# A change to a kernel

A Trainium2 kernel in Tile. Each change is traced through the code before it is run; then its result is given, and at the end why.

## The inputs

From the reference program:

~~~python
D_MODEL = 1024
BATCH = 1
SEQ = 256
DEPTH = 1
PLE_DIM = 256
EPS = 1e-6
SSD_HEADS = 16
SSD_HEAD_DIM = 64
SSD_INNER = SSD_HEADS * SSD_HEAD_DIM
SSD_GROUPS = 2
SSD_STATE = 64
SSD_CONV = 4
SSD_CHUNK = 128
SSD_CONV_CH = SSD_INNER + 2 * SSD_GROUPS * SSD_STATE
ATT_HEADS = 16
ATT_HEAD_DIM = 64
ATT_INNER = ATT_HEADS * ATT_HEAD_DIM
MOBA_BLOCK = 256
MOBA_TOPK = 3
MOBA_QCHUNK = 16
ROPE_THETA = 10000.0
IN_SPLITS = (SSD_INNER, SSD_CONV_CH, SSD_HEADS, ATT_INNER, ATT_INNER, ATT_INNER, D_MODEL, D_MODEL)
IN_WIDTH = 7440
N_GROUPS = 4
EXPERTS_PER_GROUP = 8
TOPK_IN_GROUP = 2
D_EXPERT = 256
HY_WIDTH = 512
HY_ORDER = 2
SHORT_CONV = 3
FILTER_EMB = 33
FILTER_HIDDEN = 64
DECAY_TARGET = 1e-2
FAST_DECAY = 0.3
SLOW_DECAY = 1.5
MIN_DECAY = math.log(DECAY_TARGET) / SLOW_DECAY
MAX_DECAY = math.log(DECAY_TARGET) / FAST_DECAY
MLA_HEADS = 8
QK_NOPE = 64
QK_ROPE = 32
QK_DIM = QK_NOPE + QK_ROPE
V_DIM = 64
Q_LORA = 384
KV_LORA = 256
ATTN_WIDTH = MLA_HEADS * V_DIM
def setup_inputs(seed=0):
    out = dict(first_inputs(seed))
    for name, value in second_inputs(seed + 1).items():
        if name != "x":
            out[name + "_2"] = value
    return out
def setup_inputs(seed=0):
    import zlib
    import numpy as np
    out = dict(_drawn_inputs(seed))
    spreads = {}
    factors = {'b_router_group': 8.0,
     'b_router_expert': 3.567,
     'ple_norm_w': 6.897,
     'g_norm_2': 8.0,
     'b_gate_2': 8.0,
     'b_short_2': 8.0,
     'b_f1_2': 8.0,
     'freq_1_2': 8.0,
     'b_f2_2': 8.0,
     'freq_2_2': 8.0,
     'hy_bias_2': 3.079,
     'g_cq_2': 64.0,
     'g_ckv_2': 64.0,
     'g_qn_2': 64.0,
     'g_kn_2': 64.0}
    for name, (base, spread) in spreads.items():
        noise = np.random.default_rng([zlib.crc32(name.encode()), seed]).standard_normal(out[name].shape)
        drawn = base * np.exp(spread * noise) if base else spread * noise
        out[name] = __import__('jax').numpy.asarray(drawn.astype(out[name].dtype))
    for name, factor in factors.items():
        out[name] = (out[name] * factor).astype(out[name].dtype)
    return out
~~~

## The kernel

This version passes the check below. Parts that the changes do not touch are left out, as marked.

~~~python
import math
from contextlib import ExitStack, nullcontext
import numpy as np
import concourse.bass as bass
import concourse.tile as tile
from concourse import mybir
from concourse._compat import with_exitstack
F32 = mybir.dt.float32
F32R = mybir.dt.float32r
BF16 = mybir.dt.bfloat16
I32 = mybir.dt.int32
AF = mybir.ActivationFunctionType
OP = mybir.AluOpType
AX = mybir.AxisListType
PSUM = bass.MemoryType.PSUM
P = 128
NT = 2
T = 256
D = 1024
KD = 8
# ... lines 21 to 23 left out
NQ = 8
# ... lines 25 to 34 left out
NHA = 3
YB = 9
PLO = "ao0B ao1A gh2A gh2B ho1A ho1B hy1B hy2A hy2B hy4B hy5B low0A low1A low2A pg0A pg0B pg1B uq0B uq1A wo1A wo1B wo3A za0A za0B za1A za1B"
# ... lines 38 to 43 left out
WQ = {(1, 0, 0): 10}
PHI = ""
# ... lines 46 to 51 left out
NHC = 4
# ... lines 53 to 96 left out
        self.tiles, self.n = tiles, n
# ... lines 98 to 106 left out
def tile_two_blocks(ctx: ExitStack, tc: tile.TileContext, a: dict, tap=None, upto="all"):
    nc = tc.nc
    V, S, G, PE, SP = nc.vector, nc.scalar, nc.gpsimd, nc.tensor, nc.sync
    SH = G
    tap = tap or (lambda name, ap: None)
    def pool(stack, name, bufs=1, **k):
# ... lines 113 to 115 left out
    ring = pool(ctx, "ring", NR)
    ps = pool(ctx, "ps", 1, space=PSUM)
    def mm(out, lhsT, rhs, start, stop, **k):
        return PE.matmul(out=out, lhsT=lhsT, rhs=rhs, start=start, stop=stop, **k)
    def hp(tag):
        return tc.high_priority(HPD[tag]) if tag in HPD else nullcontext()
    def follow(i):
        return tc.keep_in_program_order(i)
    def act(out, in_, func, **k):
        return S.activation(out=out, in_=in_, func=func, **k)
    def tt(out, in0, in1, op):
        return V.tensor_tensor(out=out, in0=in0, in1=in1, op=op)
# ... lines 128 to 133 left out
        return V.scalar_tensor_tensor(out=out, in0=in0, scalar=s, in1=in1, op0=op0, op1=op1)
    def gs(out, in0, s1, op0, s2, op1):
        return G.tensor_scalar(out=out, in0=in0, scalar1=s1, scalar2=s2, op0=op0, op1=op1)
    def psum(tag, shape, name):
        tag = PTG.get(name, tag)
        return ps.tile(shape, F32, tag=tag, bufs={"mm": 2, "sc": 4, "tr": 2}[tag], name=name)
    xpool = pool(ctx, "xpool")
    x_t = xpool.tile([P, NT, D], F32, tag="x", name="x_t")
# ... lines 142 to 145 left out
    ident = cst[:, 0:128]
# ... lines 147 to 160 left out
    ones = const.tile([P, P], F32, name="ones")
# ... lines 162 to 166 left out
    def to_split(src, hi, lo):
        act(hi, src, AF.Copy)
        tt(lo, src, hi.bitcast(F32), OP.subtract)
    class Split:
        def __init__(self, hl, srcs, kt, n, load=None, pool_lo=(), pool_hi=(), first=False):
            self.kp = min(kt, max(1, HW // n))
            self.parts = []
            for i, k in enumerate(range(0, kt, self.kp)):
# ... lines 175 to 180 left out
                hi = hl.tile([P, m, n], F32R, tag="wsh", name="wsh")
                lo = hl.tile([P, m, n], F32R, tag="wsl", name="wsl")
# ... lines 183 to 194 left out
        def hi(self, k, c0, c1):
            return self.parts[k // self.kp][0][:, k % self.kp, c0:c1]
        def lo(self, k, c0, c1):
# ... lines 198 to 224 left out
    def tm_tile(out, w, x, t, c0, c1, kn=KD, ks=None):
        xh, xl = x
        tsl = slice(t * P, (t + 1) * P)
        for k in ks or range(kn):
            wh, wl = w.hi(k, c0, c1), w.lo(k, c0, c1)
            for i, (l, r) in enumerate(((xh, wh), (xh, wl), (xl, wh))):
                mm(out, l[:, k, tsl], r, k + i == 0, k == kn - 1 and i == 2)
    def tm_halves(out, w, x, halves=(0, 1)):
        for n in halves:
            for t in range(NT):
                for k in range(4 * n, 4 * n + 4):
                    wh, wl = w.hi(k, 0, T), w.lo(k, 0, T)
                    for i, (l, r) in enumerate(((x[0], wh), (x[0], wl), (x[1], wh))):
                        mm(out[:, t, :], l[:, k, t * P : (t + 1) * P], r, k + t + i == 0, k == KD - 1 and t == 1 and i == 2,
                           skip_group_check=True)
    def tm_pair(out, w, x, c0, c1, late=(6, 7)):
        xh, xl = x
        order = [[k for k in range(KD) if k not in late], list(late)]
        for n, ks in enumerate(order):
# ... lines 244 to 269 left out
    def transposed_pair(src, wname, hi, lo, k, tag="tr"):
# ... lines 271 to 278 left out
    def transposed(src, wname, hi, lo, tag="tr"):
# ... lines 280 to 287 left out
        V.tensor_reduce(out=ss, in_=parts, axis=AX.X, op=OP.add)
# ... lines 289 to 299 left out
    def eload(i, after=None):
# ... lines 301 to 311 left out
    def quad_weights(q):
        while len(loaded) < 24 * q + 24:
            loaded.append(eload(len(loaded)))
        w = loaded[24 * q : 24 * q + 24]
        return w[:16], w[16:]
    with ExitStack() as pa:
        hl = pool(pa, "ahl", NHA)
# ... lines 319 to 335 left out
        ones_b = ones.bitcast(BF16)[:, 0:P]
# ... lines 337 to 341 left out
        for i in range(2):
            v0.append(ring.tile([P, 4, 260], F32, tag="w", name="w"))
# ... lines 344 to 349 left out
        for t in range(NT):
            xs = [x_t[:, t, hf * 512 : hf * 512 + 512] for hf in range(2)]
# ... lines 352 to 398 left out
        for j in range(5):
            p = proj(h, "pxbc")
            with hp(f"cv{j}"):
# ... lines 402 to 404 left out
                for c in range(2):
# ... lines 406 to 410 left out
                    th = s1("th")
# ... lines 412 to 416 left out
            if j == 0:
# ... lines 418 to 428 left out
                ang, args = s2("ang")[:, 0, :], s2("args")
# ... lines 430 to 447 left out
        follow(V.tensor_copy(id_b, ident))
        msl_b = mid.tile([P, 2, P], BF16, name="msl_b")
        V.tensor_copy(msl_b, mask_sl.rearrange("p (o l) -> p o l", o=1).broadcast_to([P, 2, P]))
# ... lines 451 to 453 left out
        with hp("dt"):
            tt(dtr.rearrange("p t (a b) -> p t a b", a=4), vdt[:, :, :, 256:260],
               rc("dt_bias").rearrange("p (o a b) -> p o a b", o=1, a=4).broadcast_to([P, NT, 4, 4]), OP.add)
# ... lines 457 to 471 left out
            stt(da, dt, -1.0, ae.rearrange("p (o h) -> p o h", o=1).broadcast_to([P, NT, 16]), OP.mult, OP.mult)
        xdt = b8("xdt", [P, NT, D])
        for t in range(NT):
            for k in range(0, KD, 4):
                p = psum("tr", [P, 4, P], "pxt")
                for j in range(4):
                    PE.transpose(p[:, j, :], xf[:, k + j, t * P : (t + 1) * P], ident)
                with hp("xd"):
                    tt(xdt[:, t, k * P : (k + 4) * P].rearrange("p (h d) -> p h d", d=64),
                       p.rearrange("p j (e d) -> p (j e) d", d=64),
                       dt[:, t, 2 * k : 2 * k + 8].rearrange("p (h o) -> p h o", o=1).broadcast_to([P, 8, 64]),
                       OP.mult)
        cb = mid.tile([P, 2, 3, P], F32, name="cb")
        for g in range(2):
            p = psum("tr", [P, 3, P], "pcb")
# ... lines 487 to 490 left out
            act(cb[:, g, :, :], p, AF.Copy)
# ... lines 492 to 497 left out
        def z_chunk(j):
            p = proj(h, "pz")
            with hp(f"z{j}"):
                th = s2("thz")
                act(th, p, AF.Tanh, scale=0.5)
                stt(zs[:, 2 * j : 2 * j + 2, :], th, 1.0, p, OP.add, OP.mult)
        def ssd_group(j):
            g = j // 2
            L = mid.tile([P, 4, 3, P], F32, tag="t6", name="L", bufs=2)
            for hq in range(2):
                r = psum("sc", [P, 2, NT, P], "pr")
                mm(r[:, :, 0, :], id_b, msl_b, True, False, skip_group_check=True)
                for e in range(2):
                    hd = 4 * j + 2 * hq + e
                    mm(r[:, e], hsel[0:48, hd : hd + 1].broadcast_to([48, P]), arow[0:48], False, False,
                       skip_group_check=True)
# ... lines 514 to 518 left out
                mm(r[:, :, 1, :], id_b, msl_b, False, True, skip_group_check=True)
# ... lines 520 to 522 left out
            for hq in range(2):
                i = 2 * j + hq
                with hp(f"lc{j}"):
                    Lf = L[:, 2 * hq : 2 * hq + 2].rearrange("p h b l -> p h (b l)")
                    tt(Lf, Lf, cb[:, g, :, :].rearrange("p (o b) l -> p o (b l)", o=1).broadcast_to([P, 2, 3 * P]), OP.mult)
                py = psum("tr", [P, T], "py")
                for e in range(2):
                    e4 = 2 * hq + e
                    hd = 4 * j + e4
                    o = py[64 * e : 64 * e + 64, :]
                    mm(o, xdt[:, 0, hd * 64 : hd * 64 + 64], L[:, e4, 0:2, :], True, False)
                    mm(o[:, P:], xdt[:, 1, hd * 64 : hd * 64 + 64], L[:, e4, 2, :], False, True)
                with hp(f"ye{j}"):
                    yt = s1("yt")
                    stt(yt, xf[:, i, :], vc("d_skip", i), py, OP.mult, OP.add)
                    stt(zs[:, i, :], yt, 0.5, zs[:, i, :], OP.mult, OP.mult)
        y = lt("yh", "yh"), lt("yl", "yl")
        def ssd_norm(g):
            sl = slice(4 * g, 4 * g + 4)
            with hp(f"sq{g}"):
                sq = mid.tile([P, 4, T], F32, tag="t6", name="sq", bufs=2)
                act(sq, zs[:, sl, :], AF.Square)
                sqs = s1("sqs")
                V.tensor_reduce(out=sqs, in_=sq.rearrange("p i l -> p l i"), axis=AX.X, op=OP.add)
            p = psum("tr", [P, 2], "pss")
            for t in range(NT):
                mm(p[:, t : t + 1], sqs[:, t * P : (t + 1) * P], ones[:, 0:1], True, True)
            with hp(f"rr{g}"):
# ... lines 551 to 554 left out
                for t in range(NT):
                    ts(dg[:, t, :], ident, rr[:, t : t + 1], OP.mult)
            rs = psum("tr", [P, T], "prs")
            mm(rs, ones, dg.rearrange("p t l -> p (t l)"), True, True)
            with hp(f"yn{g}"):
                for i in range(4 * g, 4 * g + 4):
                    stt(zs[:, i, :], zs[:, i, :], vc("ssd_norm_w", i), rs, OP.mult, OP.mult)
                    to_split(zs[:, i, :], y[0][:, i, :], y[1][:, i, :])
        at = lt("ath", "ath"), lt("atl", "atl")
        def attn_group(i, q, k, steps):
            pss = [psum("sc", [P, 3, P], f"psc{e}") for e in range(4)]
            for t in range(NT):
                for e in range(4):
                    r = slice(64 * (e // 2), 64 * (e // 2) + 64)
# ... lines 569 to 593 left out
            for hq in range(2):
                po = psum("tr", [P, T], "po")
                pts = []
                for e in range(2):
                    ptp = psum("sc", [P, 3, P], "ptp")
                    for b in range(3):
                        PE.transpose(ptp[:, b, :], pt[:, 2 * hq + e, b, :], ident)
                    pT = rope_p.tile([P, 3, P], F32, tag="pT", name="pT", bufs=2)
                    with hp(f"pT{i}"):
                        if e == 0:
                            act(pT, ptp, AF.Copy)
                        else:
                            V.tensor_copy(pT, ptp)
                    pts.append(pT)
                for e in range(2):
                    hs = slice(64 * (2 * hq + e), 64 * (2 * hq + e) + 64)
# ... lines 610 to 613 left out
                with hp(f"as{i}"):
                    to_split(po, at[0][:, r, :], at[1][:, r, :])
        def rope(p, tag):
            A, Bm = s2("rA"), s2("rB")
            tt(A, p, cos_t.rearrange("p (o l) -> p o l", o=1).broadcast_to([P, 2, T]), OP.mult)
            tt(Bm, p, sin_t.rearrange("p (o l) -> p o l", o=1).broadcast_to([P, 2, T]), OP.mult)
            r = rope_p.tile([P, 2, T], F32, tag="uq", name=tag + "r", bufs=2)
            tt(r, A[:, 0:1, :].broadcast_to([P, 2, T]), Bm[:, 1:2, :].broadcast_to([P, 2, T]), OP.subtract)
# ... lines 622 to 625 left out
        def prefetch(n, after=None):
            for _ in range(min(n, NE9 + 3 * NE2 + NK + NE3 - len(loaded))):
                loaded.append(eload(len(loaded), after))
# ... lines 629 to 634 left out
        def gate_then(p):
            tg = late.tile([P, 2, T], F32, tag="tg", name="tg", bufs=2)
            act(tg, p, AF.Tanh, scale=0.5)
            gates.append(tg)
        advance(proj_steps(h, "pq", q_then), 99)
        pac = psum("tr", [P, 2, 32], "pac")
        follow(mm(pac[:, 0, :], tri, da.rearrange("p t h -> p (t h)"), True, True))
        mm(pac[:, 1, 0:16], ones, da[:, 0, :], True, True)
# ... lines 643 to 646 left out
        pat = psum("tr", [P, NT, P], "pat")
# ... lines 648 to 650 left out
        act(arow[0:48], pat[0:48], AF.Copy)
        tt(arow[32:48], pat[32:48], arow[32:48].bitcast(F32), OP.subtract)
        hsel = small.tile([P, 16], F32R, name="hsel")
        follow(V.tensor_copy(hsel[0:32], ident[0:32, 0:16]))
        follow(V.tensor_copy(hsel[32:48], ident[32:48, 32:48]))
# ... lines 656 to 658 left out
        for i in range(4):
# ... lines 660 to 663 left out
            for o in ORD[i]:
# ... lines 665 to 668 left out
                else:
                    attn_group(i, q, k, proj_steps(h, "pq", q_then) if i < 3 else proj_steps(h, "pg", gate_then))
# ... lines 671 to 679 left out
        def gate():
            if not gates:
                gate_then(proj(h, "pg"))
            return gates.pop()
# ... lines 684 to 692 left out
        for j in range(4):
            sl = slice(2 * j, 2 * j + 2)
# ... lines 695 to 699 left out
            with hp(f"so{j}"):
                stt(tg, tg, 1.0, p, OP.add, OP.mult)
                tt(m1[:, sl, :], m1[:, sl, :], tg, OP.add)
                to_split(m1[:, sl, :], m[0][:, sl, :], m[1][:, sl, :])
# ... lines 704 to 707 left out
        def x1_chunk(j):
            sl = slice(j * T, (j + 1) * T)
            p = psum("tr", [P, 2, T], "pxm")
            for i in range(2):
                for t in range(NT):
                    k = 2 * j + i
                    PE.transpose(p[:, i, t * P : (t + 1) * P], x_t[:, t, k * P : (k + 1) * P], ident)
            act(xj[:, 0, :], x_t[:, 0, sl], AF.Square, accum_out=ssx[:, 0, j : j + 1])
            V.tensor_tensor_reduce(xj[:, 1, :], x_t[:, 1, sl], x_t[:, 1, sl], 1.0, 0.0, OP.mult, OP.add,
                                   ssx[:, 1, j : j + 1])
            hw = late.tile([P, 2, T], F32, tag="tg", bufs=2, name="hw")
            for i in range(2):
                k = 2 * j + i
                ts(hw[:, i, :], p[:, i, :], vc("moe_norm_w", k), OP.mult)
                for t in range(NT):
                    mm(plg[:, t, :], hw[:, i, t * P : (t + 1) * P], wr[:, k, :], k == 0 and t == 0, k == KD - 1,
                       skip_group_check=True)
        for j in range(4):
# ... lines 726 to 729 left out
                tm_halves(p, w, m, (n,))
                if n == 0 and j > 0:
                    with hp(f"xc{j}"):
                        x1_chunk(j - 1)
            sl = slice(j * T, (j + 1) * T)
            with hp(f"xo{j}"):
                for t in range(NT):
                    stt(x_t[:, t, sl], p[:, t, :], 0.5, x_t[:, t, sl], OP.mult, OP.add)
        x1_chunk(3)
        tap("x1", x_t)
    if upto == "A":
        return
    with ExitStack() as pm:
        erp["er1"] = er1 = pool(pm, "er1", NE1)
        mo = pool(pm, "mo")
# ... lines 745 to 767 stand in the diff
        for t in R:
            stt(lg[:, t, :], plg[:, t, :], rstd[:, t : t + 1], rc("b_router"), OP.mult, OP.add)
        for t in R:
            V.tensor_reduce(out=gm[:, t], in_=lg[:, t, 0:4], axis=AX.X, op=OP.max)
        for t in R:
            stt(gq[:, t], lg[:, t, 0:4], gm[:, t], desc4, OP.is_equal, OP.mult)
        for t in R:
            V.tensor_reduce(out=gqm[:, t], in_=gq[:, t], axis=AX.X, op=OP.max)
        for t in R:
            ts(goh[:, t, :, 0], gq[:, t], gqm[:, t], OP.is_equal)
        for t in R:
            tt(pr[:, t], lg[:, t, 4:36].rearrange("p (g e) -> p g e", g=4), bc(goh[:, t], 8), OP.mult)
        for t in R:
            V.tensor_reduce(out=es[:, t], in_=pr[:, t].rearrange("p g e -> p e g"), axis=AX.X, op=OP.add)
        es_o = [es[:, t].rearrange("p (o e) -> p o e", o=1).broadcast_to([P, 8, 8]) for t in R]
        es_i = [bc(es[:, t].rearrange("p (e o) -> p e o", o=1), 8) for t in R]
        for t in R:
            tt(eq[:, t], es_o[t], es_i[t], OP.is_equal)
        for t in R:
            tt(beat[:, t, :, 0:8], es_o[t], es_i[t], OP.is_gt)
        for t in R:
            tt(beat[:, t, :, 8:16], eq[:, t], low8, OP.mult)
# ... lines 790 to 793 left out
        for t in R:
            tt(asg[:, t], bc(goh[:, t], 8), a8[:, t].broadcast_to([P, 4, 8]), OP.mult)
        keep_warm(W1)
        prk = psum("tr", [P, 3, 32], "prk")
        mm(prk[:, 0, :], stri_b, asgf[:, 0, :], True, True)
        mm(prk[:, 1, :], stri_b, asgf[:, 1, :], True, False)
        mm(prk[:, 1, :], ones_b, asgf[:, 0, :], False, True)
        mm(prk[:, 2, :], ones_b, asgf[:, 0, :], True, False)
        mm(prk[:, 2, :], ones_b, asgf[:, 1, :], False, True)
        pos = st("pos", 32)
        stt(pos, prk[:, 0:2, :], 1.0, asgf, OP.add, OP.mult)
        ohs = {}
        def make_oh(q):
            es_ = slice(4 * q, 4 * q + 4)
            oh = mo.tile([P, NT, 4, CAP], F32, tag="oh", bufs=2, name="oh")
            for t in range(NT):
                tt(oh[:, t], bc(pos[:, t, es_].rearrange("p (e o) -> p e o", o=1), CAP),
                   iota1.rearrange("p (o s) -> p o s", o=1).broadcast_to([P, 4, CAP]), OP.is_equal)
            ohs[q] = oh.rearrange("p t e s -> p t (e s)")
        cnt = mo.tile([P, 1], F32, name="cnt")
        cnti = mo.tile([P, 1], I32, name="cnti")
        comb = st("comb", NQ, 5)
        comb4 = comb[:, :, :, 0:4]
        def combine_weights():
            gd, gw, ex, w1, w2 = st("gd", 4), st("gw", 1), st("ex", 1), st("w1", 1), st("w2", 1)
            tt(gd, lg[:, :, 0:4], bc(gm, 4), OP.subtract)
            act(gd, gd, AF.Exp)
            V.tensor_reduce(out=gw, in_=gd, axis=AX.X, op=OP.add)
            V.reciprocal(gw, gw)
            oh12, tv, vv = st("oh12", 2, 8), st("tv", 2, 8), st("vv", 2, 1)
            for i in range(2):
                ts(oh12[:, :, i, :], rk, float(i), OP.is_equal)
                tt(tv[:, :, i, :], oh12[:, :, i, :], es, OP.mult)
            V.tensor_reduce(out=vv, in_=tv, axis=AX.X, op=OP.add)
            tt(ex, vv[:, :, 1, :], vv[:, :, 0, :], OP.subtract)
            act(ex, ex, AF.Exp)
            ts(w1, ex, 1.0, OP.add)
            V.reciprocal(w1, w1)
            tt(w1, w1, gw, OP.mult)
            tt(w2, w1, ex, OP.mult)
            ew = st("ew", 1, 8)
            tt(oh12[:, :, 0, :], oh12[:, :, 0, :], bc(w1, 8), OP.mult)
            tt(oh12[:, :, 1, :], oh12[:, :, 1, :], bc(w2, 8), OP.mult)
            tt(ew[:, :, 0, :], oh12[:, :, 0, :], oh12[:, :, 1, :], OP.add)
            for t in R:
                tt(comb4[:, t].rearrange("p (g e) b -> p g e b", g=4), bc(goh[:, t], 8).rearrange("p g (e b) -> p g e b", b=4),
                   ew[:, t].broadcast_to([P, 4, 8]).rearrange("p g (e b) -> p g e b", b=4), OP.mult)
                V.tensor_copy(comb[:, t, :, 4:5], rstd[:, t : t + 1].rearrange("p (q o) -> p q o", q=1).broadcast_to([P, NQ, 1]))
            V.tensor_reduce(out=cnt, in_=prk[:, 2, :], axis=AX.X, op=OP.max)
            V.tensor_copy(cnti, cnt)
        acc = [psum("sc", [P, 512], f"acc{i}") for i in range(4)]
        xe = mo.tile([P, KD, P], F32, name="xe")
        filler = None
        def fill():
# ... lines 848 to 929 stand in the diff
        er3s.close()
        erp["er1b"] = pool(pm, "er1b", NE3)
        quad(2)
        er2s.close()
        er9s.close()
        ftabs = pool(ctx, "ftabs", side="right")
        sK = ftabs.tile([P, 2, 2, 512], F32, name="sK")
        sL = ftabs.tile([P, 2, 2, 512], F32, name="sL")
        ftab = ftabs.tile([P, 4, P], F32R, name="fth"), ftabs.tile([P, 4, P], F32R, name="ftl")
        with ExitStack() as pf:
            ft = pool(pf, "ft")
            fw = ft.tile([P, 2433], F32, name="fw")
            SP.dma_start(fw[0:65, :], a["w_filt"])
            delta = ft.tile([1, 512], F32, name="delta")
            SP.dma_start(delta, a["delta"])
            raw_f = ft.tile([P, 4, P], F32, name="raw_f")
            SP.dma_start(raw_f, a["dft_f"])
            dec = ft.tile([P, 3, 512], F32, name="dec")
# ... lines 948 to 954 stand in the diff
                sin_reduced(hx[0:64, :], r, t_, k_)
                return hx
            def filters():
                h1 = layer(w1f, zT, 0)
                to_split(raw_f, *ftab)
                yield
                h2 = layer(w2f, h1[0:64, :], 1)
                V.memset(h2[64:65, :], 0.0)
# ... lines 963 to 969 stand in the diff
                for o in range(2):
                    parts = []
                    for side in (((0, 0, 0), (1, P, 2)), ((0, P + 1, 1), (1, 0, 0))):
                        ks = []
# ... lines 974 to 980 stand in the diff
                        for op in (OP.add, OP.subtract):
                            kc = ft.tile([P, 512], F32, tag="kc", bufs=2, name="kc")
                            tt(kc, ks[0], ks[1], op)
                            parts.append([ft.tile([P, 512], F32R, tag="k" + n, bufs=4, name="k" + n) for n in "hl"])
                            to_split(kc, *parts[-1])
                        yield
                    for i in range(2):
                        pg_ = []
# ... lines 989 to 995 stand in the diff
                        tt(sK[:, o, i, :], sK[:, o, i, :], pg_[1], OP.add)
                        yield
            quad(3)
            filler = filters()
            quad(4)
            quad(5)
            quad(6)
            for _ in filler:
                pass
            filler = None
        tap("sK", sK)
        tap("sL", sL)
        ctabs = ExitStack()
        ctab = pool(ctabs, "ctab", side="right")
        ple = ctab.tile([P, NT, D], F32, name="ple")
        fnw = ctab.tile([P, D], F32, name="fnw")
        with ExitStack() as pp:
            pt_ = pool(pp, "pp")
            phl = pool(pp, "phl", 2)
            pT = pt_.tile([P, 2, T], F32, name="pT_")
            G.dma_start(pT, a["p"])
            def load_ple(i):
                raw = pt_.tile([P, 1, D], F32, name=f"raw_ple{i}")
                G.dma_start(raw, a["w_ple"][:, i : i + 1, :])
                return raw
            pp_ = pt_.tile([P, 2, T], F32R, name="pph"), pt_.tile([P, 2, T], F32R, name="ppl")
            wraw = [load_ple(i) for i in range(2)]
            def ple_product():
                to_split(pT, *pp_)
                wp = Split(phl, None, 2, D, lambda i: wraw[i])
                yield
# ... lines 1027 to 1033 stand in the diff
            with tc.If(nover > CAP), ExitStack() as po_:
# ... lines 1035 to 1041 stand in the diff
                        ts(xo[:, t, :], x_t[:, t, ks], rstd[:, t : t + 1], OP.mult)
                        PE.transpose(p[:, t * P : (t + 1) * P], xo[:, t, :], ident)
                    ts(ho[k // 4][:, k % 4, :], p, vc("moe_norm_w", k), OP.mult)
                co = st("co", 32)
                ts(co, pos, float(CAP), OP.is_gt)
                for t in range(NT):
                    co4 = co[:, t].rearrange("p (q e) -> p q e", e=4)
                    stt(co4, co4, 0.5, comb4[:, t], OP.mult, OP.mult)
                with tc.For_i(0, 32) as e:
                    ow = []
                    for i in range(6):
                        w = ov.tile([P, 1024], F32, tag="w", bufs=6, name="wo")
                        SP.dma_start(w, a["w_e"][bass.ds(e, 1), i].rearrange("o p n -> p (o n)"))
                        ow.append(w)
                    for t in range(NT):
# ... lines 1057 to 1066 stand in the diff
                        for f in range(2):
                            PE.transpose(pht[:, f, :], th[:, f * P : (f + 1) * P], ident)
                        hT = mo.tile([P, 2, P], F32, tag="hT", name="hTo")
                        act(hT, pht, AF.Copy)
                        for c in range(2):
                            p = psum("mm", [P, 512], "pyo")
                            for f in range(2):
                                mm(p, hT[:, f, :], ow[4 + f][:, c * 512 : (c + 1) * 512], f == 0, f == 1)
                            sl = slice(c * 512, (c + 1) * 512)
                            tt(x_t[:, t, sl], x_t[:, t, sl], p, OP.add)
            filler = ple_product()
            quad(7)
            for _ in filler:
                pass
            filler = None
        tap("ple", ple)
        tap("x2", x_t)
    if upto == "M":
        return
    with ExitStack() as pc:
        hl = pool(pc, "chl", NHC)
# ... lines 1088 to 1092 left out
        def c8(slots, name, dt=F32, shape=None, n=4):
            return Stack([c4(i, name + str(i), dt, shape) for i in slots], n)
# ... lines 1095 to 1098 left out
        def wc(name, j, kt=KD, n=T):
            lo, hi = ([i for i in range(2) if f"{name}{j}{'AB'[i]}" in s.split()] for s in (PLO, PHI))
            with hp(f"c{name}{j}"):
                return Split(hl, lambda i: a["w_c"][C_OFF[name, j] + i], kt, n, pool_lo=lo, pool_hi=hi)
# ... lines 1103 to 1115 left out
        follow(ts(hb16, vec[:, o0 : o0 + 16], 0.5, OP.mult))
        g = c8((0, 1), "gh_", F32R), c8((2, 3), "gl_", F32R)
        with hp("gT"):
            transposed(x_t, "ple_norm_w", *g)
        w = wc("pg", 0)
        follow(SP.dma_start(fnw, a["row"][:, ROW_COLS["final_norm_w"][0] :].partition_broadcast(P)))
        ss = small.tile([P, NT], F32, tag="ss", name="ss_p")
        junk = c4(12, "junk", shape=[P, D])
        with hp("sqp"):
            for t in range(NT):
                act(junk, x_t[:, t, :], AF.Square, accum_out=ss[:, t : t + 1])
# ... lines 1127 to 1131 left out
        for j in range(4):
            if j:
                w = wc("pg", j)
            p = psum("mm", [P, 2, T], "ppg")
            if "pg" in CMJ:
                for t in range(NT):
                    tm_tile(p[:, t, :], w, g, t, 0, T)
            else:
                tm_halves(p, w, g)
            if j:
                transposed_pair(x_t, "g_norm_2", *hu, 2 * j - 2)
            sl = slice(j * T, (j + 1) * T)
            with hp(f"pe{j}"):
                jk = y2k("jk")
                for t in range(NT):
                    th = s1("thp")
                    act(th, p[:, t, :], AF.Tanh, scale=r2h[:, t : t + 1])
                    stt(th, th, 1.0, ple[:, t, sl], OP.add, OP.mult)
                    stt(x_t[:, t, sl], th, 0.5, x_t[:, t, sl], OP.mult, OP.add)
                    act(jk[:, t, :], x_t[:, t, sl], AF.Square, accum_out=ssx[:, t, j : j + 1])
                    (V if j == 3 else G).tensor_tensor(out=x_t[:, t, sl], in0=x_t[:, t, sl], in1=fnw[:, sl], op=OP.mult)
                    act(jk[:, t, :], x_t[:, t, sl], AF.Square, accum_out=ssw[:, t, j : j + 1])
        transposed_pair(x_t, "g_norm_2", *hu, 6)
# ... lines 1155 to 1166 left out
        def low_chunk(c0, n):
            w = wc("low", c0 // 256, KD, n)
            p = psum("mm", [P, 2, T], "pcq")
            tm_pair(p, w, hu, 0, n)
            with hp(f"lo{c0 // 256}"):
                for t in range(NT):
                    act(cqs[:, t, c0 : c0 + n], p[:, t, :n], AF.Copy, scale=r34[:, t : t + 1])
        low_chunk(0, 256)
        xn = c8((10, 11), "xn2", shape=[P, D], n=1)
        ts(xn[:, 0, :], x_t[:, 0, :], r34[:, 0:1], OP.mult)
        act(xn[:, 1, :], x_t[:, 1, :], AF.Copy, scale=r34[:, 1:2])
        h = kept("h2")
        if LOQ == 0:
            low_chunk(256, 256)
        with hp("h2"):
# ... lines 1182 to 1185 left out
        x4 = x_t
        for t in range(NT):
            G.tensor_scalar(out=x4[:, t, :], in0=x_t[:, t, :], scalar1=r3[:, t : t + 1], scalar2=1.0, op0=OP.mult,
# ... lines 1189 to 1199 left out
        for k in range(5):
            p = psum("tr", [P, T], "pct")
            for t in range(NT):
                PE.transpose(p[:, t * P : (t + 1) * P], cqn[:, t, k * P : (k + 1) * P], ident)
            (dh, dl), w, i = (cq, vc("g_cq_2", k), k) if k < 3 else (ckv, vc("g_ckv_2", k - 3), k - 3)
            act(dh[:, i, :], p, AF.Copy, scale=w)
# ... lines 1206 to 1211 left out
        to_split(raw, *gtab)
# ... lines 1213 to 1215 left out
        def up_proj():
            for j in range(2):
                w = wc("uq", j, 3, 384)
                for t in range(NT):
                    p = psum("mm", [P, 384], "puq")
                    tm_tile(p, w, cq, t, 0, 384, 3)
                    with hp("qs"):
                        act(q_s[:, t, 4 * j : 4 * j + 4, :].rearrange("p h d -> p (h d)"), p, AF.Copy)
            w = wc("ukv", 0, 2, 1024)
            for t in range(NT):
                for c in range(2):
                    p = psum("mm", [P, 4, P], "pukv")
                    tm_tile(p.rearrange("p h d -> p (h d)"), w, ckv, t, c * 512, c * 512 + 512, 2)
                    with hp("ks"):
                        act(k_s[:, t, 4 * c : 4 * c + 4, 0:64], p[:, :, 0:64], AF.Copy)
                        if (t, c) in VSA:
                            act(v_s[:, t, 4 * c : 4 * c + 4, :], p[:, :, 64:128], AF.Copy)
                        else:
                            V.tensor_copy(v_s[:, t, 4 * c : 4 * c + 4, :], p[:, :, 64:128])
            for t in range(NT):
                V.tensor_copy(k_s[:, t, :, 64:96],
                              cqs[:, t, 640:672].rearrange("p (o d) -> p o d", o=1).broadcast_to([P, 8, 32]))
        def qk_head(src, gname, tag):
# ... lines 1239 to 1241 left out
            for t in range(NT):
                for i, (c0, gg) in enumerate(((0, g1), (16, g2), (16, g1), (0, g2))):
                    G.tensor_tensor(out=tab[:, t, i, :], in0=rcos[:, t, c0 : c0 + 16], in1=gg, op=OP.mult)
            with hp(tag):
# ... lines 1246 to 1253 left out
                for t in range(NT):
                    if gi:
                        (G if t in KNG else V).tensor_tensor(out=src[:, t], in0=src[:, t], in1=rh[:, t].broadcast_to([P, 8, 96]), op=OP.mult)
                    t1, t2 = src[:, t, :, 64:80], src[:, t, :, 80:96]
                    tmp = y2k("rt", shape=[P, 4, 8, 16])
                    for i, tx in enumerate((t1, t2, t1, t2)):
                        G.tensor_tensor(out=tmp[:, i], in0=tx, op=OP.mult,
                                        in1=tab[:, t, i, :].rearrange("p (o d) -> p o d", o=1).broadcast_to([P, 8, 16]))
# ... lines 1262 to 1264 left out
            for hd in range(0, 8, 2):
                p = psum("tr", [P, 2, T], "pqk")
                for e in range(2):
                    for t in range(NT):
                        PE.transpose(p[0:96, e, t * P : (t + 1) * P], src[:, t, hd + e, :], ident)
                gv = vc("g_nope", gi)[0:96]
                act(dst[0:96, hd : hd + 2, :], p[0:96], AF.Copy, scale=gv)
            return dst, rh
        us = [c4((10, 11, 13)[i], "u%d" % i) for i in range(3)]
        def hy_chunk(j):
            p = proj(h, "hy", j)
            with hp(f"hy{j}"):
# ... lines 1277 to 1279 left out
                act(u[:, :, 1 : T + 1], p, AF.Copy)
# ... lines 1281 to 1291 left out
        def token_major(src, put):
            for t in range(NT):
                p = psum("tr", [P, 512], "put")
                for i in range(4):
                    PE.transpose(p[:, i * P : (i + 1) * P], parity(src[:, i, :])[:, t, :], ident)
                put(t, p)
        def spectrum(o, zc):
            up = [None] * 4
            for c in (0, 2, 1, 3):
                up[c] = p = psum("sc", [P, 512], "pU")
                for n, (l, r) in enumerate(((0, 0), (0, 1), (1, 0))):
                    mm(p, ftab[l][:, c, :], zc[r][:, c // 2, :], n == 0, n == 2)
            Y = c8((2, 8), "Yh", F32R, [P, 2, 512], 2), c8((3, 9), "Yl", F32R, [P, 2, 512], 2)
            def tmp(name):
                return y2k(name, shape=[P, 512])
            with hp(f"sp{o}"):
                u, v = [], []
                for i in range(2):
                    od = tmp("od")
                    act(od, up[2 + i], AF.Copy)
                    for lst, op in ((u, OP.add), (v, OP.subtract)):
                        lst.append(tmp("uv"))
                        tt(lst[-1], up[i], od, op)
                for i, op in ((0, OP.subtract), (1, OP.add)):
                    yw = []
                    for side, x, k in ((0, u, sK), (1, v, sL)):
# ... lines 1318 to 1322 left out
                        yw.append(f)
                    sd = tmp("sd")
                    tt(sd, yw[0], yw[1], OP.add)
                    to_split(sd, Y[0][:, i, :], Y[1][:, i, :])
                    tt(yw[0], yw[0], yw[1], OP.subtract)
                    to_split(yw[0], Y[0][:, 2 + i, :], Y[1][:, 2 + i, :])
            return Y
        def silu2(dst, name, j):
            p = proj(h, name, j)
            with hp(f"si{name}{j}"):
                th = y2k("thz")
                act(th, p, AF.Tanh, scale=0.5)
                stt(dst[:, 2 * j : 2 * j + 2, :], th, 1.0, p, OP.add, OP.mult)
# ... lines 1336 to 1345 left out
        def inverse(Y, t, name):
            p = psum("tr", [P, 512], name)
            n = 0
            for c in (2 * t, 2 * t + 1):
                for l, y_ in ((0, 0), (0, 1), (1, 0)):
                    mm(p, gtab[l][:, c, :], Y[y_][:, c, :], n == 0, n == 5)
                    n += 1
            return p
        def first_spectrum():
            v = c4(0, "vth", F32R, [P, NT, 512]), c4(1, "vtl", F32R, [P, NT, 512])
            with hp("v1"):
                token_major(us[0], lambda t, p: to_split(p, v[0][:, t, :], v[1][:, t, :]))
            tap("u0", us[0])
            st_["Y"] = spectrum(0, v)
        def first_gate():
            st_["x1"] = x1t = c4(10, "x1t", shape=[P, NT, 512])
            with hp("x1"):
                token_major(us[1], lambda t, p: act(x1t[:, t, :], p, AF.Copy))
# ... lines 1364 to 1464 left out
        for br in range(2):
            for j in range(2):
# ... lines 1467 to 1473 left out
                for cc in range(2):
# ... lines 1475 to 1478 left out
                    sl = slice(4 * j + 2 * cc, 4 * j + 2 * cc + 2)
# ... lines 1480 to 1487 left out
        for j in range(4):
            w = wc("wo", j)
            p = psum("mm", [P, 2, T], "pwo2")
            sl = slice(j * T, (j + 1) * T)
# ... lines 1492 to 1500 left out
def _parts(w, kt, n, width=1024):
# ... lines 1502 to 1504 left out
    for j in range(c.shape[0]):
        parts = []
# ... lines 1507 to 1515 left out
def _prep(inp):
# ... lines 1517 to 1539 left out
    wg, wu, wd = (g["w_exp_" + n][0].reshape(NQ, 4, -1, w) for n, w in (("gate", 256), ("up", 256), ("down", 1024)))
# ... lines 1541 to 1573 left out
    th = np.pi * (((2 * np.arange(P)[:, None, None] + 1) * (2 * np.arange(P)[None, None, :] + np.arange(NT)[None, :, None])) % 1024) / 512.0
# ... lines 1575 to 1628 left out
def kernel(**inputs):
# ... lines 1630 to 1632 left out
    arrays, args = {}, {}
    for name, m in _prep(inputs).items():
        arrays[f"in_{name}"] = m
        args[name] = nc.dram_tensor(f"in_{name}", m.shape, mybir.dt.from_np(m.dtype), kind="ExternalInput").ap()
    args["out"] = nc.dram_tensor("out_0", (P, NT, D), F32, kind="ExternalOutput").ap()
# ... lines 1638 to 1641 left out
~~~

## The check

Each version is built for the chip and then run in the instruction-level simulator with its race detector on. The run must end, and the outputs must be finite and agree with the reference within bounds. A version can fail by a data race, a semaphore race, a deadlock, NaN or inf, wrong values, a read of memory that it has not written, or a refusal by the build. The simulator fills memory that was never written with NaN and refuses most reads of bytes that still belong to an earlier tile. Tile gives a tile its slot at its first write; tiles of one tag take their slots in the order in which the code first writes them, while other ready work may be reordered; a deadlock over slots is found when the kernel is built. The race detector takes semaphore waits and drains, with what follows from them, as order. Queue order serves between TensorE's matmuls and transposes, except in the row-tile case below; on another engine it does not order a compute instruction's write after an earlier compute instruction's read, whatever the distance. It also counts as data races, when nothing orders them, two engines on one PSUM bank and 32-partition quadrant, reads included; two matmuls from different row tiles of one tiling mode into one bank and quadrant; and two Pool instructions in which different Q7 cores both read or both write the same 16 partitions, the cores being counted from each operand's start partition. A wait on an engine's compute instruction covers its earlier compute instructions. Most reads of SBUF or PSUM bytes last written under another tensor's name are refused, padding included.

## Change 1, to the kernel above

~~~diff
--- before.py
+++ after.py
@@ -745,23 +745,30 @@
         erp["er0"] = pool(pm, "er0", NE0)
         rstd = rstd_of("m", row_ss("m", ssx, mo), D, mo)
         quad_weights(0)
-        ones_b = mo.tile([P, P], BF16, name="ones_b")
+        bits = mo.tile([P, 2, P], BF16, tag="Yl", name="bits")
+        ones_b, stri_b = bits[:, 0, :], bits[:, 1, :]
         V.memset(ones_b, 1.0)
-        stri_b = mo.tile([P, P], BF16, name="stri_b")
         V.tensor_copy(stri_b, stri)
+        warm_b = ones.bitcast(BF16)[:, 0:P]
+        def pmm(*args, **k):
+            return follow(mm(*args, **k))
+        def ptranspose(out, in_):
+            return follow(PE.transpose(out, in_, ident))
         def keep_warm(n):
             if n:
                 p = psum("tr", [P, 2, P], "pwarm")
                 for _ in range(n):
-                    mm(p, ones_b, ones_b.rearrange("p (o n) -> p o n", o=1).broadcast_to([P, 2, P]), True, True)
+                    pmm(p, warm_b, warm_b.rearrange("p (o n) -> p o n", o=1).broadcast_to([P, 2, P]), True, True)
         def st(name, *sh, dt=F32):
             return mo.tile([P, NT, *sh], dt, name=name)
         def bc(ap, n):
             return ap.broadcast_to([*ap.shape[:-1], n])
-        lg, gm, goh, gq, gqm = st("lg", 36), st("gm", 1), st("goh", 4, 1), st("gq", 4), st("gqm", 1)
-        pr, es = st("pr", 4, 8), st("es", 8)
+        lg = mo.tile([P, NT, 36], F32, tag="Q", name="lg")
+        gm, goh, gq, gqm = st("gm", 1), st("goh", 4, 1), st("gq", 4), st("gqm", 1)
+        pr = mo.tile([P, NT, 4, 8], F32, tag="hT", name="pr")
+        es = st("es", 8)
         beat = mo.tile([P, NT, 8, 16], F32, tag="hT", name="beat")
-        eq = mo.tile([P, NT, 8, 8], F32, tag="th", name="eq")
+        eq = mo.tile([P, NT, 8, 8], F32, tag="Yh", name="eq")
         rk, a8, asg = st("rk", 8), st("a8", 1, 8), st("asg", 4, 8, dt=BF16)
         asgf = asg.rearrange("p t g e -> p t (g e)")
         R = range(NT)
@@ -848,82 +855,114 @@
             if filler is not None:
                 next(filler, None)
         def gather(q):
-            make_oh(q)
             for k in range(0, KD, 2):
                 p = psum("tr", [P, 2, P], "pxe")
                 for i in range(2):
                     for t in range(NT):
-                        mm(p[:, i, :], x_t[:, t, (k + i) * P : (k + i + 1) * P], ohs[q][:, t, :], t == 0, t == 1)
+                        pmm(p[:, i, :], x_t[:, t, (k + i) * P : (k + i + 1) * P], ohs[q][:, t, :], t == 0, t == 1)
                 act(xe[:, k, :], p[:, 0, :], AF.Copy, scale=vc("moe_norm_w", k))
                 ts(xe[:, k + 1, :], p[:, 1, :], vc("moe_norm_w", k + 1), OP.mult)
-        def quad(q):
-            if q == 0:
-                gather(0)
-                combine_weights()
-            ohf = ohs[q]
-            wg, wd = quad_weights(q)
-            if q + 1 < NQ:
-                quad_weights(q + 1)
-            pg = psum("mm", [P, 512], "pgu")
-            for k in range(KD):
-                for j in range(4):
-                    mm(pg[32 * j : 32 * j + 32, :], xe[:, k, 32 * j : 32 * j + 32],
-                       wg[4 * (k // 2) + j][:, k % 2, :], k == 0, k == KD - 1)
-                if k % 2:
-                    fill()
-            pqt = psum("tr", [P, T], "pqt")
-            for t in range(NT):
-                PE.transpose(pqt[:, t * P : (t + 1) * P], ohf[:, t, :], ident)
-            last = q == NQ - 1
-            Q = mo.tile([P, T], F32 if last else F32R, tag="Q", name="Q")
-            V.tensor_copy(Q, pqt)
+        scales, waiting, slots = {}, [], {}
+        def slot_weights(q):
             pcs = psum("tr", [P, 5], "pcs")
             for t in range(NT):
-                mm(pcs, ohf[:, t, :], comb[:, t, q, :], t == 0, t == 1)
+                pmm(pcs, ohs[q][:, t, :], comb[:, t, q, :], t == 0, t == 1)
             cj = mo.tile([P, 4], F32, tag="cj", bufs=2, name="cj")
             cs = mo.tile([P, 1], F32, tag="cs", bufs=2, name="cs")
             hr = mo.tile([P, 1], F32, tag="hr", bufs=2, name="hr")
             ts(hr, pcs[:, 4:5], 0.5, OP.mult)
             V.tensor_tensor_reduce(cj, pcs[:, 0:4], blk4, 2.0, 0.0, OP.mult, OP.add, cs)
             stt(cs, cs, hr, hr, OP.mult, OP.mult)
-            th = mo.tile([P, T], F32, tag="th", name="thm")
+            scales[q] = hr, cs
+        def slot_rows(q):
+            pqt = psum("tr", [P, T], "pqt")
+            for t in range(NT):
+                ptranspose(pqt[:, t * P : (t + 1) * P], ohs[q][:, t, :])
+            slots[q] = Q = mo.tile([P, T], F32 if q == NQ - 1 else F32R, tag="Q", name="Q")
+            V.tensor_copy(Q, pqt)
+        def gate_up(q, ks, pg, wg):
+            for k in ks:
+                for j in range(4):
+                    pmm(pg[32 * j : 32 * j + 32, :], xe[:, k, 32 * j : 32 * j + 32],
+                        wg[4 * (k // 2) + j][:, k % 2, :], k == 0, k == KD - 1)
+        def scatter(q, c, p):
+            Y = [mo.tile([P, 512], F32R, tag=n, name="Y" + n[-1]) for n in ("Yh", "Yl")]
+            to_split(p, *Y)
+            def add():
+                for i, y in enumerate(Y):
+                    for t in range(NT):
+                        pmm(acc[2 * t + c], slots[q][:, t * P : (t + 1) * P], y, q == 0 and i == 0, False,
+                            skip_group_check=True)
+            return add
+        def down(q, wd, hT, py, fs, cs):
+            for f in fs:
+                for c in cs:
+                    for j in range(4):
+                        if q == NQ - 1 and (f, c, j) in WQ:
+                            keep_warm(WQ[f, c, j])
+                        pmm(py[c][32 * j : 32 * j + 32, :], hT[:, f, 32 * j : 32 * j + 32],
+                            wd[4 * f + j][:, 0, c * 512 : (c + 1) * 512], f == 0, f == 1)
+        def last_scatter(q, py):
+            for c in range(2):
+                for n in range(2):
+                    sl = slice(n * T, (n + 1) * T)
+                    y = mo.tile([P, T], F32, tag=("Yh", "Yl")[n], name="Y")
+                    act(y, py[c][:, sl], AF.Copy)
+                    for t in range(NT):
+                        pmm(acc[2 * t + c][:, sl], slots[q][:, t * P : (t + 1) * P], y, False, n == 1,
+                            skip_group_check=True)
+                        xs = x_t[:, t, c * 512 + n * T : c * 512 + n * T + T]
+                        tt(xs, xs, acc[2 * t + c][:, sl], OP.add)
+        def quad(q):
+            last = q == NQ - 1
+            if q == 0:
+                make_oh(0)
+                gather(0)
+                combine_weights()
+            wg, wd = quad_weights(q)
+            if not last:
+                quad_weights(q + 1)
+                make_oh(q + 1)
+            pg = psum("mm", [P, 512], "pgu")
+            gate_up(q, (0, 1), pg, wg)
+            while waiting:
+                waiting.pop()()
+            if q == 0:
+                slot_weights(0)
+            slot_rows(q)
+            fill()
+            for k in range(2, KD, 2):
+                gate_up(q, (k, k + 1), pg, wg)
+                fill()
+            hr, cs = scales.pop(q)
+            th = mo.tile([P, T], F32, tag="Yh", name="thm")
             act(th, pg[:, 0:T], AF.Tanh, scale=hr)
             stt(th, th, 1.0, pg[:, 0:T], OP.add, OP.mult)
             stt(th, th, cs, pg[:, T:], OP.mult, OP.mult)
-            if q + 1 < NQ:
+            if last:
+                fill()
+            else:
                 gather(q + 1)
-            else:
-                fill()
             pht = psum("tr", [P, 2, P], "pht")
             for f in range(2):
-                PE.transpose(pht[:, f, :], th[:, f * P : (f + 1) * P], ident)
+                ptranspose(pht[:, f, :], th[:, f * P : (f + 1) * P])
             hT = mo.tile([P, 2, P], F32, tag="hT", name="hT")
             act(hT, pht, AF.Copy)
+            if not last:
+                slot_weights(q + 1)
             py = [psum("mm", [P, 512], f"pyd{c}") for c in range(2)]
-            for f in range(2):
-                for c in range(2):
-                    for j in range(4):
-                        if q == NQ - 1 and (f, c, j) in WQ:
-                            keep_warm(WQ[f, c, j])
-                        mm(py[c][32 * j : 32 * j + 32, :], hT[:, f, 32 * j : 32 * j + 32],
-                           wd[4 * f + j][:, 0, c * 512 : (c + 1) * 512], f == 0, f == 1)
-            fill()
-            for c in range(2):
-                for n in range(2):
-                    sl = slice(n * T, (n + 1) * T)
-                    if last:
-                        Y = [mo.tile([P, T], F32, tag="Y" + "hl"[n], name="Y")]
-                        act(Y[0], py[c][:, sl], AF.Copy)
-                    else:
-                        Y = [mo.tile([P, T], F32R, tag="Y" + i, name="Y" + i) for i in "hl"]
-                        to_split(py[c][:, sl], *Y)
-                    for t in range(NT):
-                        for i, y in enumerate(Y):
-                            mm(acc[2 * t + c][:, sl], Q[:, t * P : (t + 1) * P], y, q == 0 and n == 0 and i == 0,
-                               last and n == 1, skip_group_check=True)
-                        if last:
-                            xs = x_t[:, t, c * 512 + n * T : c * 512 + n * T + T]
-                            tt(xs, xs, acc[2 * t + c][:, sl], OP.add)
+            if last:
+                down(q, wd, hT, py, (0, 1), (0, 1))
+                fill()
+                last_scatter(q, py)
+                return
+            down(q, wd, hT, py, (0, 1), (0,))
+            add = scatter(q, 0, py[0])
+            down(q, wd, hT, py, (0, 1), (1,))
+            add()
+            waiting.append(scatter(q, 1, py[1]))
+            if q == NQ - 2:
+                waiting.pop()()
         keep_warm(W2)
         quad(0)
         quad(1)
@@ -948,7 +987,7 @@
             w1f, w2f, w3f, zT = fw[0:33, 0:64], fw[0:64, 64:128], fw[0:65, 128:2176], fw[0:33, 2176:2433]
             def layer(w, x, i):
                 p = psum("tr", [P, T + 1], "pfl")
-                mm(p[0:64, :], w, x, True, True)
+                pmm(p[0:64, :], w, x, True, True)
                 r, k_, t_ = (ft.tile([64, T + 1], F32, tag=n, name=n) for n in ("fr", "fk", "ftm"))
                 ts(r, p[0:64, :], vc("filt", 2 * i)[0:64], OP.add, vc("filt", 2 * i + 1)[0:64], OP.mult)
                 hx = ft.tile([P, T + 1], F32, tag="fh", bufs=2, name="fh")
@@ -963,7 +1002,7 @@
                 V.memset(h2[64:65, 0:1], 1.0)
                 yield
                 p = psum("tr", [P, 512], "pdc")
-                mm(p, ones[0:1, :], delta, True, True)
+                pmm(p, ones[0:1, :], delta, True, True)
                 for i in range(3):
                     act(dec[:, i, :], p, AF.Exp, scale=vc("decay", i))
                 yield
@@ -974,7 +1013,7 @@
                         for d, c0, i in side:
                             p = psum("tr", [P, 512], "pkf")
                             c = (2 * o + d) * 512
-                            mm(p, h2[0:65, c0 : c0 + P], w3f[:, c : c + 512], True, True)
+                            pmm(p, h2[0:65, c0 : c0 + P], w3f[:, c : c + 512], True, True)
                             kf = ft.tile([P, 512], F32, tag="kf", bufs=4, name="kf")
                             tt(kf, p, dec[:, i, :], OP.mult)
                             ks.append(kf)
@@ -989,7 +1028,7 @@
                         for c in (i, 2 + i):
                             p = psum("tr", [P, 512], "psp")
                             for n, (l, r) in enumerate(((0, 0), (0, 1), (1, 0))):
-                                mm(p, ftab[l][:, c, :], parts[c][r], n == 0, n == 2)
+                                pmm(p, ftab[l][:, c, :], parts[c][r], n == 0, n == 2)
                             pg_.append(p)
                         act(sK[:, o, i, :], pg_[0], AF.Copy)
                         tt(sL[:, o, i, :], sK[:, o, i, :], pg_[1], OP.subtract)
@@ -1027,7 +1066,11 @@
                 for t in range(NT):
                     for c in range(2):
                         p = psum("tr", [P, 512], "pple")
-                        tm_tile(p, wp, pp_, t, c * 512, c * 512 + 512, 2)
+                        n = 0
+                        for k in range(2):
+                            for l, r in ((0, wp.hi), (0, wp.lo), (1, wp.hi)):
+                                pmm(p, pp_[l][:, k, t * P : (t + 1) * P], r(k, c * 512, c * 512 + 512), n == 0, n == 5)
+                                n += 1
                         act(ple[:, t, c * 512 : c * 512 + 512], p, AF.Copy)
                         yield
             nover = nc.values_load(cnti[0:1, 0:1], min_val=0, max_val=512)
@@ -1035,7 +1078,7 @@
                 ov = pool(po_, "ov")
                 ho = tuple(ov.tile([P, KD // 2, T], F32, tag="ho", bufs=2, name="ho") for _ in range(2))
                 for k in range(KD):
-                    xo = mo.tile([P, NT, P], F32, tag="th", name="xo")
+                    xo = mo.tile([P, NT, P], F32, tag="hT", name="xo")
                     ks = slice(k * P, (k + 1) * P)
                     p = psum("tr", [P, T], "pxo")
                     for t in range(NT):
@@ -1057,10 +1100,10 @@
                         p = psum("mm", [P, 512], "pgo")
                         for k in range(KD):
                             mm(p, ho[k // 4][:, k % 4, t * P : (t + 1) * P], ow[k // 2][:, 512 * (k % 2) : 512 * (k % 2) + 512], k == 0, k == KD - 1)
-                        th = mo.tile([P, T], F32, tag="th", name="tho")
+                        th = mo.tile([P, T], F32, tag="Yh", name="tho")
                         act(th, p[:, 0:T], AF.Tanh, scale=0.5)
                         stt(th, th, 1.0, p[:, 0:T], OP.add, OP.mult)
-                        cc = mo.tile([P, 1], F32, tag="cs", bufs=2, name="cc")
+                        cc = ov.tile([P, 1], F32, tag="cc", bufs=2, name="cc")
                         V.tensor_copy(cc, co[:, t, bass.ds(e, 1)])
                         stt(th, th, cc, p[:, T:], OP.mult, OP.mult)
                         pht = psum("tr", [P, 2, P], "phto")
~~~

### Trace

1. Hunks in order.
- 745: `ones_b`, `stri_b` become views of one tile `bits`, tag "Yl". New `warm_b`, a BF16 view of `ones`. New `pmm`, `ptranspose`, wrapped in `follow`. Tags: `lg` to "Q", `pr` to "hT", `eq` to "Yh".
- 848: `quad` is split into helpers. `make_oh(q + 1)` and `slot_weights(q + 1)` move earlier. `Y` tiles grow to 512 columns. `th` moves to tag "Yh". The `c = 1` scatter is deferred through `waiting`.
- 948 to 989: filter matmuls into "tr" become `pmm`.
- 1027: `tm_tile` is written out with `pmm`.
- 1035, 1057: inside `tc.If`, `xo` goes to "hT", `tho` to "Yh", `cc` to pool `ov`.

2. Slots. `mo = pool(pm, "mo")` takes the default `bufs=1`, so "Q", "hT", "Yh" and "Yl" have one slot each. "oh", "cj", "cs" and "hr" have two. PSUM "mm" and "tr" have 2, "sc" has 4, held by `acc`. TensorE work issued through `pmm` stays in program order.

3. Tag "Yl". Are `bits` readers finished before the first `Yl`? The `prk` matmuls read `stri_b` and `ones_b` before `quad(0)`. `keep_warm(WQ[...])` in quad 7 now reads `warm_b`, so it no longer needs `ones_b`. Any use in lines 790 to 793 is left out but precedes `prk`. The slot is free by `scatter(0, 0)`.

4. `warm_b`. The same expression, `ones.bitcast(BF16)[:, 0:P]`, views the first 256 bytes per partition of `ones`, in pool `const`, under its own name. `ones` is already read as a full matmul operand in `ssd_norm`, so the bytes are written. The patterns of 1.0f read as 0.0 and 1.0 in BF16, which are finite. The output `pwarm` is 256 columns and nothing reads it.

5. Tag "Q". `lg` is last read by `tt(gd, lg[:, :, 0:4], bc(gm, 4), ...)` in `combine_weights`, which precedes `slot_rows(0)` and does not depend on `Q`. Does `Q(q+1)` overwrite `Q(q)` before the deferred add? In `quad(q+1)`, `waiting.pop()()` stands before `slot_rows(q)`. The closure reads `slots[q]` with its own `q`. The add matmuls precede the `pqt` transposes on TensorE, so the copy into the new `Q` waits only on earlier work.

6. Tag "hT". First writes run `pr`, then `beat`. `beat[:, t, :, 0:8]` reads `es_o`, made by the reduces of `pr`; those reduces do not depend on `beat`, so `pr` can finish first. `eq` in "Yh" is read by `tt(beat[..., 8:16], eq, low8)` long before `thm`.

7. Tag "Yh", quad 0. The sequence is `thm`, `Yh(c0)`, `Yh(c1)`, then the next `thm`.
- `thm` is read last by the `pht` transposes, which come before `down`, and `to_split(py[0])` comes after `down`.
- `Yh(c0)` is read by `add()`, which is traced before `scatter(q, 1, ...)` allocates.
- `Yh(c1)` is read at the pop in `quad(1)`, after `gate_up(1, (0, 1))`. That `gate_up` needs `xe`, `wg` and a "mm" slot, none of which depend on the new `thm`.
No cycle forms here.

8. PSUM "mm". The order is `pg(q)`, `py0`, `py1`, `pg(q+1)`. `py1` takes the slot of `pg(q)`, freed by `stt(th, th, cs, pg[:, T:])`. `pg(q+1)` takes the slot of `py0`, freed by the c0 split, which needs only `down(..., (0,))`. `py0(q+1)` needs `py1(q)` freed by the c1 split. That split waits on `add()` for c0, earlier on TensorE. Is c0 complete when it is split? `down(q, wd, hT, py, (0, 1), (0,))` runs both `f` with `f == 0` as start, on column quadrant `32 * j`, so it is.

9. Tags "oh", "cs", "hr". `oh(q+1)` takes the slot of `oh(q-1)`, whose last reader is `slot_rows(q-1)` in the previous quad. `oh(q)` is read by `gather(q)`, `slot_weights(q)` and `slot_rows(q)` while still live. `hr(q+1)` is written while at most `hr(q)` is live. `hr(7)` and `cs(7)` are written in quad 6, live across `tc.If`, and hold a "cs" slot, but `cc` now lives in `ov`, so the block does not compete for it. `oh(7)` also crosses the block, and the block takes no "oh" slot.

10. PSUM "tr". `pqt`, `pcs`, `pxe` and `pht` each have their readers traced straight after their writers. In the printed filter code every `yield` follows the readers of its tiles: `pdc` after three `act`, `pkf` after `tt(kf, ...)`, and the `psp` pair after `sK`/`sL`. Fills per middle quad are now 1 + 3 = 4 in place of 5. Quads 4 to 6 give 12 steps for the 11 yields of `filters`, so `for _ in filler` has nothing left to drain.

11. Written-bits of `acc`. The Trainium skill, PSUM — Partial Sum Buffer, states that the start flag clears the bits of the whole bank on the quadrants written, and that later matmuls add where the bit is set. Each `acc[2 * t + c]` is one bank of 512 columns. Start is `q == 0 and i == 0`, once per `(t, c)`. For c1 that matmul runs in `quad(1)`, still first in its bank, over 128 partitions and all columns. Quads 1 to 6 add. Output is 512 fp32, within the limit, and both operands are F32R. `last_scatter` matches the old last branch, including its stop flag and mid-group read.

12. The `tc.If` block. Is an add pending across it? `if q == NQ - 2: waiting.pop()()` issues the c1 add of quad 6, so "Yh" and "Yl" are free and `waiting` is empty for quad 7. Inside, `xo` in "hT" is written for both `t` and read by both transposes within one `k`. `tho` in "Yh" is read by transposes before `hTo` is written in "hT". `xe` for quad 7 is gathered in quad 6, before the block changes `x_t`. The old code gathered at the same point, and `last_scatter` adds afterwards.

13. Pool closes. After `quad(1)` and `quad(2)` the pending add reads only `mo` tiles and `acc`, so `er3s.close()` and `er2s.close()` cut nothing. `eload` is left out. Weights for `q + 1` are requested at the same place as before, and `down` still finishes in its own quad.

14. The ple product. Index order is `k`, then (hi, hi), (hi, lo), (lo, hi), with start at `n == 0` and stop at `n == 5`, equal to `tm_tile` with `kn = 2`.

15. Space in `mo` per partition. "Yh" and "Yl" grow by 1024 bytes each, +2048. Removed are "th" 1024, `ones_b` and `stri_b` 512, `lg` 288 and `pr` 256, a total of 2080. The net change is about zero, and `cc` adds two small slots in `ov`.

16. Weighing. No printed line yields a fault that is certain. The riskiest new access is the deferred read of `slots[q]` and `Yh(c1)` in single-slot tags. It is closed by `while waiting: waiting.pop()()` ahead of `slot_rows(q)`, and by the `q == NQ - 2` pop. What remains is a slot deadlock from the forced TensorE order against the unprinted weight loads. The version is expected to pass.

Verdict before the run: it passes the check (chance of passing: 77 in 100).

### Result

The version passed the check. It also gave the right result on a Trainium2 chip.

## Why change 1 passed

A near version deadlocked:

~~~text
DeadlockException: Deadlock detected!
Tile cc_5456 (needed by I-5354, BassTileConditionalBlock from kernel.py::1077) is waiting for a slot of tag 'cs' of pool 'mo' (bufs=2); only 1 of that tag's slots is held (by cs_5281), but this control-flow block can't start until as many are free as its body uses.
Tile we_5149 (needed by I-5150, InstDMACopy from kernel.py::307) is waiting for a slot of tag 'w' of pool 'er1b' (bufs=6); all of that tag's slots are held by we_5105, we_5107, we_5141, we_5143, we_5145, we_5147.
[cut]
~~~

From that version to this one:

~~~diff
--- before.py
+++ after.py
@@ -1104,5 +1104,5 @@
                         act(th, p[:, 0:T], AF.Tanh, scale=0.5)
                         stt(th, th, 1.0, p[:, 0:T], OP.add, OP.mult)
-                        cc = mo.tile([P, 1], F32, tag="cs", bufs=2, name="cc")
+                        cc = ov.tile([P, 1], F32, tag="cc", bufs=2, name="cc")
                         V.tensor_copy(cc, co[:, t, bass.ds(e, 1)])
                         stt(th, th, cc, p[:, T:], OP.mult, OP.mult)
~~~

The tightest place is the set of `mo` tiles that stay live across `with tc.If(nover > CAP)`. The change calls `slot_weights(q + 1)` inside `quad(q)`. So `cs` for quad 7 is written in quad 6, before the block, and is read by `stt(th, th, cs, pg[:, T:], OP.mult, OP.mult)` in `quad(7)`, after it. It holds one of the two "cs" slots throughout.

The deciding rule comes from the message, not from a skill page: as the message puts it for tag 'cs', this control-flow block can't start until as many of that tag's slots are free as its body uses. In the near version `cc = mo.tile([P, 1], F32, tag="cs", bufs=2, name="cc")` stands inside `for t in range(NT)`, two tiles, so the body likely needs both slots. `cs_5281`, likely quad 7's `cs`, holds one until `quad(7)` runs, and `quad(7)` follows the block. The 'er1b' line is likely a consequence of that stall.

`cc = ov.tile([P, 1], F32, tag="cc", bufs=2, name="cc")` breaks the cycle, because `ov` is opened inside the block. The `mo` form also stood in the earlier passing kernel. There each quad wrote and read its own `cs`, so none crossed the block.

`if q == NQ - 2: waiting.pop()()` likewise frees "Yh" for `tho`; a version without it was not run.

The trace in hindsight. Step 9 decided it: `cs` of quad 7 crosses `tc.If`, and `cc` in `ov` does not compete for its tag. It did not state the message's rule on free slots. Step 16 ranked the deferred scatter as riskiest, while the near version failed on "cs". The fill counts (5 to 4, 12 in all) and the byte sums (2048 added, 2080 removed) recount.

Step 2 assumed what `keep_in_program_order` does. Step 4 rested on the unprinted write of `ones`, step 3 on lines it marked as left out, and step 13 on `eload`. The pass settles step 16's doubt: the forced TensorE order did not deadlock against the weight loads.

To carry over. When a change moves a tile's write ahead of a `tc.If` block and its last read stays after the block, list every tag the block's body allocates and check that no crossing tile holds a slot the body needs.
